# A change to a kernel

A Trainium2 kernel in raw Bass. Each change is traced through the code before it is run; then its result is given, and at the end why.

## The inputs

From the reference program:

~~~python
D_MODEL = 1024
BATCH = 1
SEQ = 512
DEPTH = 1
MEM_LEN = 256
SSM_WIDTH = 512
SSM_GROUP = 16
SSM_GROUPS = SSM_WIDTH // SSM_GROUP
SSM_STATE = 64
SSM_DT_MIN = 1e-3
SSM_DT_MAX = 1e-1
SSM_EIG_CLIP = -1e-4
N_HEADS = 16
N_KV_HEADS = 4
HEAD_DIM = 64
GQA_GROUP = N_HEADS // N_KV_HEADS
CMP_BLOCK = 32
CMP_STRIDE = 16
CMP_HIDDEN = 256
SLC_BLOCK = 64
SLC_TOP_N = 8
WINDOW = 512
Q_BLOCK = 64
SEL_BIG = 1e9
X_HEADS = 4
X_HEAD_DIM = D_MODEL // X_HEADS
D_FF = 256 * ((8 * D_MODEL + 3 * 256 - 1) // (3 * 256))
DEEPNORM_ALPHA = (2.0 * DEPTH) ** 0.25
DEEPNORM_BETA = (8.0 * DEPTH) ** -0.25
LN_EPS = 1e-5
Q_WIDTH = N_HEADS * HEAD_DIM
KV_WIDTH = 2 * N_KV_HEADS * HEAD_DIM
IN_SPLITS = (SSM_WIDTH, Q_WIDTH, KV_WIDTH, KV_WIDTH, KV_WIDTH, 3 * N_HEADS, 2 * D_MODEL)
IN_WIDTH = sum(IN_SPLITS)
kernel_name = "hybrid_s5_nsa_deepnorm_layer"
~~~

The reference program's inputs, by name, type and shape:

~~~text
x: float32 [1, 512, 1024]
mem: float32 [1, 256, 1024]
ln_emb_g: float32 [1024]
ln_emb_b: float32 [1024]
w_in: float32 [1, 1024, 5168]
ssm_a_re: float32 [1, 32, 64]
ssm_a_im: float32 [1, 32, 64]
ssm_b_re: float32 [1, 32, 64, 16]
ssm_b_im: float32 [1, 32, 64, 16]
ssm_c_re: float32 [1, 32, 16, 64]
ssm_c_im: float32 [1, 32, 16, 64]
ssm_d: float32 [1, 512]
ssm_log_dt: float32 [1, 32]
ssm_w_glu: float32 [1, 512, 512]
ssm_b_glu: float32 [1, 512]
ssm_w_out: float32 [1, 512, 1024]
cmp_pos: float32 [1, 2, 32, 64]
cmp_w1: float32 [1, 2, 2048, 256]
cmp_b1: float32 [1, 2, 256]
cmp_w2: float32 [1, 2, 256, 64]
nsa_w_out: float32 [1, 1024, 1024]
w_out: float32 [1, 1024, 1024]
ln1_g: float32 [1, 1024]
ln1_b: float32 [1, 1024]
xattn_w_q: float32 [1, 1024, 1024]
xattn_w_kv: float32 [1, 1024, 2048]
xattn_w_o: float32 [1, 1024, 1024]
ln2_g: float32 [1, 1024]
ln2_b: float32 [1, 1024]
ffn_w_in: float32 [1, 1024, 5632]
ffn_w_out: float32 [1, 2816, 1024]
ln3_g: float32 [1, 1024]
ln3_b: float32 [1, 1024]
~~~

## The kernel

This version passes the check below. Parts that the changes do not touch are left out, as marked.

~~~python
import math
from contextlib import ExitStack
import concourse.bass as bass
from concourse import mybir
ALU = mybir.AluOpType
ACT = mybir.ActivationFunctionType
AX = mybir.AxisListType
F32 = mybir.dt.float32
F32R = mybir.dt.float32r
P = 128
D = 1024
T = 512
KT = D // P
MEM = 256
NG, GC, NS = 32, 16, 64
NGP = NG // 2
# ... lines 17 to 20 left out
DFF = 2816
KF = DFF // P
XH = 4
ALPHA = 2.0 ** 0.25
EPS = 1e-5
# ... lines 26 to 34 left out
STAGES = [("gmixa", 4), ("u", 4), ("gmixb", 8), ("gmixc", 2), ("glu", 2), ("gmixd", 2), ("sso", 4), ("v", 4), ("kq", 16), ("nsa", 8), ("wout", 8),
          ("xk", 8), ("xv", 8), ("xq", 8), ("xo", 8), ("fin", 2 * KF), ("fout", KF)]
# ... lines 37 to 42 stand in the diff
def unit(u):
    return 4 * (u // 16 % 2) + u % 16 // 4, u // 2 % 2, u % 2, u // 32
# ... lines 45 to 48 left out
NBLOCKS = _at
def build(nc, I, out):
    KB = 1024
    BASE = 16512
    RG = 72 * KB
    RX = 104 * KB
    RC = 202 * KB
    def at(name, shape, off, dt=F32):
        return nc.alloc_sbuf_tensor_at(name, shape, dt, offset=BASE + int(off))
    wraw = [at(f"wraw{s}", [P, 1024], s * 4 * KB) for s in range(2)]
    whi = [at(f"whi{s}", [P, 1024], (8 + s * 4) * KB, F32R) for s in range(2)]
    wlo = [at(f"wlo{s}", [P, 1024], (16 + s * 4) * KB, F32R) for s in range(2)]
    hF = at("hF", [P, KT, T], 24 * KB)
    hHi = at("hHi", [P, KT, T], 40 * KB, F32R)
    hLo = at("hLo", [P, KT, T], 56 * KB, F32R)
    G = at("G", [P, 2 * KT, T], RG)
    ident = at("ident", [P, P], RC)
    mean_w = at("mean_w", [P, P], RC + 512)
    vecT = at("vecT", [P, 72], RC + 1024)
    ET = at("ET", [P, 2, 8, NGP], RC + 1536)
# ... lines 69 to 73 left out
    posT = at("posT", [P, 2, 16], c2 + 64)
    hidb = at("hidb", [P, 4], c2 + 192)
    Dcol = at("Dcol", [P, NG], c2 + 224)
# ... lines 77 to 83 left out
    bnst = at("bnst", [P, 4, 2, 6], c2 + 992)
    bnmv = at("bnmv", [P, 4, 2], c2 + 1184)
    rinv = at("rinv", [P, 4], c2 + 1216)
    xtok = at("xtok", [P, 4, D], RX + 16 * KB)
# ... lines 88 to 92 left out
    rep16 = at("rep16", [GC, 8, GC], RX + 75 * KB)
    dT = at("dT", [GC, NG], RX + 75 * KB + 512)
# ... lines 95 to 99 left out
    sp = {n: at("sp_" + n, [P, NGP], RX + 94 * KB + i * 64) for i, n in enumerate(
# ... lines 101 to 142 left out
    mHi = at("mHi", [P, KT, T], RX, F32R)
    mLo = at("mLo", [P, KT, T], RX + 16 * KB, F32R)
# ... lines 145 to 150 stand in the diff
    memF = at("memF", [P, 2, D], RX + 74 * KB)
    kxT = at("kxT", [P, KT, MEM], RX + 82 * KB)
    vx = at("vx", [P, 2, D], RX + 90 * KB)
    qx = at("qx", [P, KT, T], RG)
    xP = [at(f"xP{i}", [P, MEM], RG + (16 + i) * KB) for i in range(2)]
    xPT = [at(f"xPT{i}", [P, 2, T], RG + (18 + 4 * i) * KB) for i in range(2)]
    sHi = at("sHi", [P, KF, T], RG, F32R)
# ... lines 158 to 165 stand in the diff
        def sem(name):
            return ctx.enter_context(nc.semaphore(name))
        bank = [ctx.enter_context(nc.psum_tensor(f"bank{i}", [P, 512], F32)) for i in range(8)]
        w_landed = [sem("w_landed0"), sem("w_landed1")]
# ... lines 170 to 176 stand in the diff
        pool_step = sem("pool_step")
        rep_ready, dt_ready, er_ready, mag_ready = (
            sem("rep_ready"), sem("dt_ready"), sem("er_ready"), sem("mag_ready"))
        angle_ready, sin_ready, par_turned = sem("angle_ready"), sem("sin_ready"), sem("par_turned")
        var0_ready, sd0_ready, xn_ready, h0_turned = (
            sem("var0_ready"), sem("sd0_ready"), sem("xn_ready"), sem("h0_turned"))
        hf0_ready = sem("hf0_ready")
        vec_turned, vec_ready, dcol_done = sem("vec_turned"), sem("vec_ready"), sem("dcol_done")
# ... lines 185 to 208 left out
        mu_ready, xc_ready, sq_ready, var_done, var_ready, sd_ready, nrm_ready, hf_ready = (
            sem("mu_ready"), sem("xc_ready"), sem("sq_ready"), sem("var_done"), sem("var_ready"),
            sem("sd_ready"), sem("nrm_ready"), sem("hf_ready"))
        mem_turned, memhi_ready, memlo_ready, xv_ready = (
            sem("mem_turned"), sem("memhi_ready"), sem("memlo_ready"), sem("xv_ready"))
        xs_done, xmax_ready, xexp_done, xp_ready, xt_done, xpt_ready, xo_done, xohi_ready, xolo_ready = (
            sem("xs_done"), sem("xmax_ready"), sem("xexp_done"), sem("xp_ready"), sem("xt_done"),
# ... lines 216 to 223 stand in the diff
            "ffn_w_in", "ffn_w_out")}
        def rows(w):
            return w.rearrange("(k p) n -> p k n", p=P)
        TD = {"sso": 2, "kq": 10, "nsa": 26, "wout": 34, "xk": 42, "xq": 50, "xo": 58, "fout": 66}
# ... lines 228 to 235 stand in the diff
                for half in range(2):
                    sp_.dma_start(dst[half], src[half]).then_inc(w_landed[s], 16)
# ... lines 238 to 257 left out
            column_tiles("gmixa", 4, w_in, C_GM)
            for b in range(4):
                load(BLOCKS["u"] + b, b % 2, *by_k(b % 2, rows(w_in)[:, 2 * b:2 * b + 2, C_U:C_U + 512]))
            column_tiles("gmixb", 8, w_in, C_GM + 4 * P)
# ... lines 262 to 275 left out
            column_tiles("wout", 8, wX["w_out"], 0)
            column_tiles("xk", 8, wX["xattn_w_kv"], 0)
            row_tiles("xv", 8, wX["xattn_w_kv"], D)
            column_tiles("xq", 8, wX["xattn_w_q"], 0)
            column_tiles("xo", 8, wX["xattn_w_o"], 0)
            b0 = BLOCKS["fin"]
            with sp_.Fori(0, KF) as i:
# ... lines 283 to 293 stand in the diff
            for i, name in enumerate(("ssm_a_re", "ssm_a_im")):
                act.dma_start(araw[i][:, :, :], I[name][0].rearrange("(g q) n -> g q n", q=2)).then_inc(par_landed, 16)
            for r0, name in ((0, "ln_emb_g"), (8, "ln_emb_b"), (16, "ln1_g"), (24, "ln1_b"), (32, "ln2_g"),
                             (40, "ln2_b"), (48, "ln3_g"), (56, "ln3_b")):
                v = I[name] if name.startswith("ln_emb") else I[name][0]
                act.dma_start(vrows[r0:r0 + 8, :], v.rearrange("(k p) -> k p", p=P)).then_inc(vec_landed, 16)
            act.dma_start(vrows[64:68, :], I["ssm_b_glu"][0].rearrange("(k p) -> k p", p=P)).then_inc(vec_landed, 16)
# ... lines 301 to 310 left out
            def split(b, s, pair=None):
                if pair is None:
                    pair = b // 2
                act.wait_ge(w_landed[s], pair * 32 + 32)
                if not (isinstance(b, int) and b < 2):
                    act.wait_ge(w_used, b - 1)
                act.activation(whi[s][:, :], wraw[s][:, :], ACT.Copy).then_inc(w_hi_ready, 1)
            def splits_ahead(b0, s, i):
                split(i * 2 + (b0 + s + 1), (s + 1) % 2, i + (b0 // 2 + s))
            def o_hi(a, g):
                a.wait_ge(pv_done, 16 * (g + 1))
                a.activation(hHi[:, 4 * (g % 2):4 * (g % 2) + 4, g // 2 * P:(g // 2 + 1) * P],
                             bank[4 + g % 2][:, :].rearrange("p (k n) -> p k n", k=4), ACT.Copy).then_inc(ohi_ready, 1)
            def xo_hi(a, h):
# ... lines 325 to 349 stand in the diff
            for k in range(KT):
                act.wait_ge(hf0_ready, k + 1)
                act.activation(hHi[:, k, :], hF[:, k, :], ACT.Copy).then_inc(hhi_ready, 1)
            def mixer_gates(name, first, loop):
                b0 = BLOCKS[name]
                with act.Fori(0, loop) as i:
                    for s in range(2):
                        splits_ahead(b0, s, i)
                        act.wait_ge(w_used, i * 2 + (b0 + s + 1))
                        act.activation(G[:, i * 2 + (first + s), :], bank[s][:, :], ACT.Sigmoid).then_inc(tile_act, 1)
# ... lines 360 to 366 stand in the diff
                split(BLOCKS["u"] + b + 1, (b + 1) % 2)
            act.wait_ge(u1_ready, 1)
            act.wait_ge(o_ready, 2)
            act.wait_ge(pw_ready, 1)
            for half in range(2):
                act.dma_start(U8[:, :, 4 * half:4 * half + 4, :], U1[half:P:2, :, :, :]).then_inc(u1_moved, 16)
# ... lines 373 to 438 left out
            for u in range(UNITS + PV):
                if u < UNITS:
# ... lines 441 to 443 left out
                    act.activation(Sr[u % 8][:, 0:n], Sr[u % 8][:, 0:n], ACT.Exp, bias=nmax[:, u % 8:u % 8 + 1],
                                   scale=-1.0, accum_out=sums[:, qi % 2, 1 + br, h:h + 1]).then_inc(exp_done, 1)
# ... lines 446 to 458 left out
            for stage in ("nsa", "wout"):
                b0 = BLOCKS[stage]
                if stage == "wout":
                    for j in range(4):
                        act.wait_ge(mem_turned, j + 1)
                        act.activation(memHi[:, 2 * j:2 * j + 2, :], bank[2 + j][:, :].rearrange(
                            "p (k n) -> p k n", k=2), ACT.Copy).then_inc(memhi_ready, 1)
                with act.Fori(0, 4) as i:
                    for s in range(2):
                        splits_ahead(b0, s, i)
# ... lines 469 to 475 stand in the diff
                    splits_ahead(b0, s, i)
            act.wait_ge(var_ready, 1)
# ... lines 478 to 484 stand in the diff
                    splits_ahead(b0, s, i)
# ... lines 486 to 495 left out
            b0 = BLOCKS["xo"]
# ... lines 497 to 517 stand in the diff
            with act.Fori(1, KF // 2 - 1) as i:
# ... lines 519 to 532 stand in the diff
            def link(ins):
                steps[0] += 1
                ins.then_inc(pool_step, 1)
                pool.wait_ge(pool_step, steps[0])
# ... lines 537 to 544 left out
            def lo(b, s):
                pool.wait_ge(w_hi_ready, b + 1)
                pool.tensor_tensor(wlo[s][:, :], wraw[s][:, :], whi[s][:, :].bitcast(F32), ALU.subtract).then_inc(
# ... lines 548 to 553 stand in the diff
            for k in range(KT):
                h_lo(k, 0)
            lo(1, 1)
            pool.wait_ge(h0_turned, KT)
# ... lines 558 to 598 left out
            lo(BLOCKS["fin"] + 1, 1)
# ... lines 600 to 605 stand in the diff
            def link(ins):
                steps[0] += 1
                ins.then_inc(dve_step, 1)
                dve.wait_ge(dve_step, steps[0])
            def tt(o, a, b, op):
                return dve.tensor_tensor(o, a, b, op)
            dve.memset(nmax[:, :], 0.0).then_inc(tile_act, 2)
            dve.memset(cmax[:, :], 0.0).then_inc(tile_dve, 2)
            dve.memset(xmax[:, :], 0.0).then_inc(sf_ready, 2)
            for h in range(NH):
                half, m = slice(64 * (h % 2), 64 * (h % 2) + 64), h // 2
                dve.memset(slope_row[:, h:h + 1], SLOPES[h])
                last = dve.memset(qscale[half, m:m + 1], HD ** -0.5 / SLOPES[h])
# ... lines 619 to 624 stand in the diff
            dve.tensor_copy(v["aim"], bank[6][:, NGP:2 * NGP])
            link(dve.tensor_copy(v["dt"], bank[6][:, 2 * NGP:3 * NGP]))
            tt(v["er"], v["are"], v["dt"], ALU.mult).then_inc(er_ready, 1)
# ... lines 628 to 631 left out
                link(dve.scalar_tensor_tensor(out=v["th"], in0=v["k"], scalar=-part, in1=v["th"], op0=ALU.mult, op1=ALU.add))
            dve.tensor_scalar(v["th"], v["th"], 3.1415925, -3.1415925, ALU.min, ALU.max).then_inc(angle_ready, 1)
# ... lines 634 to 636 left out
            link(dve.tensor_scalar(v["s2"], v["s2"], -2.0, 1.0, ALU.mult, ALU.add))
# ... lines 638 to 674 left out
            cmul(ET, 2, 2, ET, 0, power(ET, 1))
# ... lines 676 to 704 stand in the diff
                dve.wait_ge(ct_turned, ri + 1)
                for q in range(2):
                    last = dve.tensor_copy(Ct[64 * q:64 * q + 64, ri, :, :], bank[4 + ri][:, :].rearrange(
                        "p (g q c) -> p q g c", q=2, c=GC)[64 * q:64 * q + 64, q])
# ... lines 709 to 901 left out
            with dve.Fori(0, 4) as i:
                for s in range(2):
                    dve.wait_ge(w_used, i * 2 + (b0 + s + 1))
                    tt(mF[s][:, :], bank[s][:, :], G[:, i * 2 + (s + KT), :], ALU.mult).then_inc(tile_dve, 1)
                    dve.wait_ge(tile_dve, i * 2 + (TD["nsa"] + s + 1))
                    tt(mF[s][:, :], mF[s][:, :], G[:, i * 2 + s, :], ALU.add).then_inc(mf_ready, 1)
                    dve.wait_ge(mhi_ready, i * 2 + (s + 1))
                    tt(mLo[:, i * 2 + s, :], mF[s][:, :], mHi[:, i * 2 + s, :].bitcast(F32), ALU.subtract).then_inc(
                        mlo_ready, 1)
            for j in range(4):
# ... lines 912 to 943 stand in the diff
                    last = dve.tensor_copy(vx[:, a, 512 * half:512 * half + 512], bank[2 + 2 * a + half][:, :])
            last.then_inc(xv_ready, 1)
            b0 = BLOCKS["xq"]
            with dve.Fori(0, 4) as i:
                for s in range(2):
                    dve.wait_ge(w_used, i * 2 + (b0 + s + 1))
# ... lines 950 to 957 left out
            for n in range(NX + 3):
# ... lines 959 to 969 left out
                if 0 <= c < NX:
# ... lines 971 to 974 left out
                    dve.tensor_copy(xPT[h % 2][:, :, P * qi:P * qi + P], bank[4 + c % 2][:, 0:MEM].rearrange(
# ... lines 976 to 984 stand in the diff
                    dve.wait_ge(w_used, i * 4 + (b0 + 2 * t + 2))
                    dve.wait_ge(sg_ready, i * 2 + (t + 1))
                    tt(sF[t][:, :], sg[t][:, :], bank[2 * t + 1][:, :], ALU.mult).then_inc(sf_ready, 1)
# ... lines 988 to 1002 stand in the diff
                return pe.matmul(o, w, a, start=start, stop=stop)
            def mm3(o, w_hi, w_lo, a_hi, a_lo, start, stop):
# ... lines 1005 to 1022 stand in the diff
            for i in range(3):
                last = pe.transpose(bank[6][:, NGP * i:NGP * i + NGP], araw[i][:, :, :].rearrange("g q n -> g (q n)"),
                                    ident[0:NGP, 0:NGP])
            last.then_inc(par_turned, 1)
            pe.wait_ge(vec_landed, 16 * 12)
# ... lines 1028 to 1031 left out
            last.then_inc(vec_turned, 1)
            pe.wait_ge(xn_ready, 4)
            for k in range(KT):
# ... lines 1035 to 1041 stand in the diff
            mm(bank[6][:, 0:NG], rep16[:, :, :].rearrange("p j c -> p (j c)"), dT[:, :], True, True).then_inc(dcol_done, 1)
            pe.wait_ge(c_landed, 64)
            for ri in range(2):
                for t in range(4):
# ... lines 1046 to 1053 stand in the diff
                pe.wait_ge(w_lo_ready, BLOCKS["u"] + b + 1)
                for kk in range(2):
                    k = 2 * b + kk
                    w = slice(512 * kk, 512 * kk + 512)
                    for r in range(4):
                        a_hi, a_lo = hHi[:, k, r:T:4], hLo[:, k, r:T:4]
# ... lines 1060 to 1086 left out
            for j in range(4):
                for gp in range(8 * (j % 2), 8 * (j % 2) + 8):
                    for q in range(2):
# ... lines 1090 to 1096 stand in the diff
                if q >= 2:
                    pe.wait_ge(y_ready, 2 * (q - 1))
                for e in range(8):
                    g = 8 * q + e
                    gp, half = g // 2, slice(64 * (g % 2), 64 * (g % 2) + 64)
# ... lines 1102 to 1190 left out
            for u in range(UNITS + PV):
                if u < UNITS:
# ... lines 1193 to 1195 left out
                    half, kv = slice(64 * e, 64 * e + 64), m // 2
# ... lines 1197 to 1239 left out
            for j in range(4):
                for kk in range(2):
                    for a in range(2):
                        c = 256 * kk + P * a
                        last = pe.transpose(bank[2 + j][:, c:c + P], memF[:, a, P * (2 * j + kk):P * (2 * j + kk) + P],
                                            ident[:, :])
# ... lines 1246 to 1263 stand in the diff
            for k in range(KT):
                s = k % 2
                pe.wait_ge(w_lo_ready, BLOCKS["xv"] + k + 1)
                for a in range(2):
                    tok = slice(P * a, P * a + P)
                    for half in range(2):
                        w = slice(512 * half, 512 * half + 512)
# ... lines 1271 to 1278 stand in the diff
            for n in range(NX + 3):
                if n < NX:
# ... lines 1281 to 1296 left out
                if n % 4 == 2 and n >= 6:
# ... lines 1298 to 1302 left out
                    for dt in range(2):
                        for kt in range(2):
                            c0 = 256 * h + P * dt
                            last = mm(bank[6 + dt][:, :], vx[:, kt, c0:c0 + P], xPT[h % 2][:, kt, :], kt == 0, kt == 1)
# ... lines 1307 to 1352 stand in the diff
        'ffn_w_in', 'ffn_w_out', 'ln3_g', 'ln3_b']
# ... lines 1354 to 1367 left out
~~~

## The check

Each version is built for the chip and then run in the instruction-level simulator with its race detector on. The run must end, and the outputs must be finite and agree with the reference within bounds. A version can fail by a data race, a semaphore race, a deadlock, NaN or inf, wrong values, a read of memory that it has not written, or a refusal by the build. The simulator fills memory that was never written with NaN and refuses most reads of bytes that still belong to an earlier tile.

## Change 1, to the kernel above

~~~diff
--- before.py
+++ after.py
@@ -37,6 +37,7 @@
 BLOCKS = {}
 UNITS = 4 * NH * 2
 SCORE_BANKS = (0, 1, 6)
+LAST_ORDER = (0, 2, 4, 6, 1, 3, 5, 7)
 TURN, PV = 5, 7
 O_STEP = 8
 CMP_SCORE, CMP_EXP, CMP_SUM, CMP_TURN, CMP_COPY = 16, 19, 21, 25, 26
@@ -145,6 +146,7 @@
     mF = [at(f"mF{i}", [P, T], RX + (32 + 2 * i) * KB) for i in range(2)]
     xc = at("xc", [P, KT, T], RX + 36 * KB)
     rstd = at("rstd", [P, T], RX + 52 * KB)
+    hsum = at("hsum", [P, T], RX + 54 * KB)
     sq = at("sq", [P, KT, T], RG)
     memHi = at("memHi", [P, KT, MEM], RX + 58 * KB, F32R)
     memLo = at("memLo", [P, KT, MEM], RX + 66 * KB, F32R)
@@ -158,8 +160,11 @@
     sLo = at("sLo", [P, KF, T], RG + 44 * KB, F32R)
     sg = [at(f"sg{i}", [P, T], RX + (56 + 2 * i) * KB) for i in range(2)]
     sF = [at(f"sF{i}", [P, T], RX + (60 + 2 * i) * KB) for i in range(2)]
-    xc3 = at("xc3", [P, KT, T], RX + 64 * KB)
-    rstd3 = at("rstd3", [P, T], RX + 80 * KB)
+    row3 = [at(f"row3{i}", [P, D], RX + (64 + 4 * i) * KB) for i in range(2)]
+    st3 = at("st3", [P, 4, 2, 6], RX + 72 * KB)
+    mv3 = at("mv3", [P, 4, 2], RX + 72 * KB + 192)
+    sd3 = at("sd3", [P, 4], RX + 72 * KB + 224)
+    shift3 = at("shift3", [P, 4], RX + 72 * KB + 256)
     otok = [at(f"otok{i}", [P, D], (40 + 4 * i) * KB) for i in range(4)]
     ctx = ExitStack()
     with ctx:
@@ -170,7 +175,8 @@
         w_hi_ready, w_lo_ready, w_used = sem("w_hi_ready"), sem("w_lo_ready"), sem("w_used")
         tile_act, tile_dve = sem("tile_act"), sem("tile_dve")
         hhi_ready, hlo_ready = sem("hhi_ready"), sem("hlo_ready")
-        x_landed, par_landed, vec_landed = sem("x_landed"), sem("par_landed"), sem("vec_landed")
+        x_landed = [sem(f"x_landed{a}") for a in range(4)]
+        par_landed, vec_landed = sem("par_landed"), sem("vec_landed")
         b_landed, c_landed, w1_landed = sem("b_landed"), sem("c_landed"), sem("w1_landed")
         xc_landed, mem_landed, u1_moved = sem("xc_landed"), sem("mem_landed"), sem("u1_moved")
         ident_ready, pool_const, dve_step = sem("ident_ready"), sem("pool_const"), sem("dve_step")
@@ -216,8 +222,11 @@
             sem("xpt_ready"), sem("xo_done"), sem("xohi_ready"), sem("xolo_ready"))
         sg_ready, sf_ready, shi_ready, slo_ready, fout_done = (
             sem("sg_ready"), sem("sf_ready"), sem("shi_ready"), sem("slo_ready"), sem("fout_done"))
-        out_turned, out_copied_a, out_copied_d, out_stored = (
-            sem("out_turned"), sem("out_copied_a"), sem("out_copied_d"), sem("out_stored"))
+        hsum_ready, last_ready, tok_turned, row3_landed = (
+            sem("hsum_ready"), sem("last_ready"), sem("tok_turned"), sem("row3_landed"))
+        var3_ready, sd3_ready, shift3_ready, norm3_done, gain3_done = (
+            sem("var3_ready"), sem("sd3_ready"), sem("shift3_ready"), sem("norm3_done"), sem("gain3_done"))
+        out_ready, out_stored = [sem("out_ready0"), sem("out_ready1")], sem("out_stored")
         block = ctx.enter_context(nc.Block())
         w_in, wX = I["w_in"][0], {k: I[k][0] for k in (
             "ssm_w_glu", "ssm_w_out", "nsa_w_out", "w_out", "xattn_w_q", "xattn_w_kv", "xattn_w_o",
@@ -228,8 +237,8 @@
         TD_END = 74
         @block.sync
         def _(sp_):
-            xt = I["x"][0].rearrange("(a p) n -> p a n", p=P)
-            sp_.dma_start(xtok[:, :, :], xt).then_inc(x_landed, 16)
+            for a in range(4):
+                sp_.dma_start(xtok[:, a, :], I["x"][0, a * P:(a + 1) * P, :]).then_inc(x_landed[a], 16)
             def load(b, s, dst, src):
                 if not (isinstance(b, int) and b < 2):
                     sp_.wait_ge(w_lo_ready, b - 1)
@@ -283,11 +292,12 @@
                 for s in range(2):
                     load(i * 2 + (b0 + s), s, *by_k(s, rows(wX["ffn_w_in"])[:, :, bass.ds(i * P + s * DFF, P)]))
             row_tiles("fout", KF, wX["ffn_w_out"], 0)
-            for tt in range(4):
-                sp_.wait_ge(out_copied_a, tt + 1)
-                sp_.wait_ge(out_copied_d, tt + 1)
-                sp_.dma_start(out[0, tt * P:(tt + 1) * P, :], otok[tt][:, :]).then_inc(out_stored, 16)
-            sp_.wait_ge(out_stored, 64)
+            for a in range(4):
+                for half in range(2):
+                    sp_.wait_ge(out_ready[half], a + 1)
+                    c = slice(512 * half, 512 * half + 512)
+                    sp_.dma_start(out[0, a * P:(a + 1) * P, c], otok[a][:, c]).then_inc(out_stored, 16)
+            sp_.wait_ge(out_stored, 8 * 16)
         @block.scalar
         def _(act):
             act.dma_start(ldt[:, :], I["ssm_log_dt"][0].rearrange("(g q) -> g q", q=2)).then_inc(par_landed, 16)
@@ -325,25 +335,16 @@
                 for dt in range(2):
                     a.wait_ge(xo_done, 2 * h + dt + 1)
                     a.activation(mHi[:, 2 * h + dt, :], bank[6 + dt][:, :], ACT.Copy).then_inc(xohi_ready, 1)
-            def squares(a, n, centred):
+            def squares(a, n):
                 for m in range(KT):
                     a.wait_ge(xc_ready, KT * (n - 1) + m + 1)
-                    a.activation(sq[:, m, :], centred[:, m, :], ACT.Square).then_inc(sq_ready, 1)
-            def affine(a, n, m, centred, col):
-                c = KT * (n - 1) + m
-                a.wait_ge(nrm_ready, c + 1)
-                a.activation(hF[:, m, :], centred[:, m, :], ACT.Identity, scale=vecT[:, col + m:col + m + 1],
-                             bias=vecT[:, col + 8 + m:col + 9 + m]).then_inc(hf_ready, 1)
-                if n < 3:
-                    a.wait_ge(hf_ready, c + 1)
-                    a.activation(hHi[:, m, :], hF[:, m, :], ACT.Copy).then_inc(hhi_ready, 1)
+                    a.activation(sq[:, m, :], xc[:, m, :], ACT.Square).then_inc(sq_ready, 1)
+            def h_hi(a, n, m, col):
+                a.wait_ge(nrm_ready, KT * (n - 1) + m + 1)
+                a.activation(hHi[:, m, :], xc[:, m, :], ACT.Identity, scale=vecT[:, col + m:col + m + 1],
+                             bias=vecT[:, col + 8 + m:col + 9 + m]).then_inc(hhi_ready, 1)
             act.wait_ge(par_landed, 48)
             act.activation(araw[2][:, :, :], ldt[:, :, None].to_broadcast([NGP, 2, NS]), ACT.Exp).then_inc(dt_ready, 1)
-            act.wait_ge(er_ready, 1)
-            act.activation(sp["er"][:, :], sp["er"][:, :], ACT.Exp).then_inc(mag_ready, 1)
-            act.wait_ge(angle_ready, 1)
-            act.activation(sp["s"][:, :], sp["th"][:, :], ACT.Sin).then_inc(sin_ready, 1)
-            act.activation(sp["s2"][:, :], sp["th"][:, :], ACT.Sin, scale=0.5).then_inc(sin_ready, 1)
             act.wait_ge(var0_ready, 1)
             act.activation(rinv[:, :], rinv[:, :], ACT.Sqrt).then_inc(sd0_ready, 1)
             split(0, 0)
@@ -360,7 +361,14 @@
             def gate_tile(b, t):
                 act.wait_ge(w_used, b + 1)
                 act.activation(G[:, t, :], bank[t % 2][:, :], ACT.Sigmoid).then_inc(tile_act, 1)
-            for t in range(4):
+            split(1, 1)
+            act.wait_ge(er_ready, 1)
+            act.activation(sp["er"][:, :], sp["er"][:, :], ACT.Exp).then_inc(mag_ready, 1)
+            act.wait_ge(angle_ready, 1)
+            act.activation(sp["s"][:, :], sp["th"][:, :], ACT.Sin).then_inc(sin_ready, 1)
+            act.activation(sp["s2"][:, :], sp["th"][:, :], ACT.Sin, scale=0.5).then_inc(sin_ready, 1)
+            gate_tile(0, 0)
+            for t in range(1, dict(STAGES)["gmixa"]):
                 split(t + 1, (t + 1) % 2)
                 gate_tile(t, t)
             for b in range(4):
@@ -469,7 +477,7 @@
                         if stage == "nsa":
                             act.wait_ge(mf_ready, i * 2 + (s + 1))
                             act.activation(mHi[:, i * 2 + s, :], mF[s][:, :], ACT.Copy).then_inc(mhi_ready, 1)
-            squares(act, 1, xc)
+            squares(act, 1)
             b0 = BLOCKS["xk"]
             with act.Fori(0, 4) as i:
                 for s in range(2):
@@ -478,7 +486,7 @@
             act.activation(rstd[:, :], rstd[:, :], ACT.Sqrt).then_inc(sd_ready, 1)
             for b in range(8):
                 split(BLOCKS["xv"] + b + 1, (b + 1) % 2)
-                affine(act, 1, b, xc, 16)
+                h_hi(act, 1, b, 16)
             b0 = BLOCKS["xq"]
             with act.Fori(0, 4) as i:
                 for s in range(2):
@@ -497,21 +505,35 @@
             with act.Fori(0, 4) as i:
                 for s in range(2):
                     splits_ahead(b0, s, i)
-            squares(act, 2, xc)
+            squares(act, 2)
             act.wait_ge(var_ready, 2)
             act.activation(rstd[:, :], rstd[:, :], ACT.Sqrt).then_inc(sd_ready, 1)
             for m in range(KT):
-                affine(act, 2, m, xc, 32)
+                h_hi(act, 2, m, 32)
+            for i, name in enumerate(("ln3_g", "ln3_b")):
+                act.dma_start(row3[i][:, :], I[name][0:1, :].to_broadcast([P, D])).then_inc(row3_landed, 16)
             b0 = BLOCKS["fin"]
-            with act.Fori(0, KF // 2) as i:
+            def gate_split(i, t):
+                split(i * 4 + (b0 + 2 * t + 1), 1, i * 2 + (b0 // 2 + t))
+            def hidden_hi(i, t, which):
+                act.wait_ge(sf_ready, i * 2 + (t + 3))
+                act.activation(sHi[:, i * 2 + t, :], sF[which][:, :], ACT.Copy).then_inc(shi_ready, 1)
+            def silu(i, t):
+                split(i * 4 + (b0 + 2 * t + 2), 0, i * 2 + (b0 // 2 + t + 1))
+                act.wait_ge(w_used, i * 4 + (b0 + 2 * t + 1))
+                act.wait_ge(sf_ready, i * 2 + (t + 1))
+                act.activation(sg[t][:, :], bank[2 * t][:, :], ACT.Silu).then_inc(sg_ready, 1)
+            gate_split(0, 0)
+            silu(0, 0)
+            gate_split(0, 1)
+            hidden_hi(0, 0, 0)
+            silu(0, 1)
+            with act.Fori(1, KF // 2) as i:
                 for t in range(2):
-                    for s in range(2):
-                        split(i * 4 + (b0 + 2 * t + s + 1), (s + 1) % 2, i * 2 + (b0 // 2 + t + s))
-                    act.wait_ge(w_used, i * 4 + (b0 + 2 * t + 1))
-                    act.wait_ge(sf_ready, i * 2 + (t + 1))
-                    act.activation(sg[t][:, :], bank[2 * t][:, :], ACT.Silu).then_inc(sg_ready, 1)
-                    act.wait_ge(sf_ready, i * 2 + (t + 3))
-                    act.activation(sHi[:, i * 2 + t, :], sF[t][:, :], ACT.Copy).then_inc(shi_ready, 1)
+                    gate_split(i, t)
+                    hidden_hi(i, t - 1, (t - 1) % 2)
+                    silu(i, t)
+            hidden_hi(KF // 2 - 1, 1, 1)
             b0 = BLOCKS["fout"]
             for s in range(2):
                 splits_ahead(b0, s, 0)
@@ -519,14 +541,13 @@
                 for s in range(2):
                     splits_ahead(b0, s, i)
             split(NBLOCKS - 1, 1)
-            squares(act, 3, xc3)
-            act.wait_ge(var_ready, 3)
-            act.activation(rstd3[:, :], rstd3[:, :], ACT.Sqrt).then_inc(sd_ready, 1)
-            for m in range(KT):
-                affine(act, 3, m, xc3, 48)
-            for tt in range(4):
-                act.wait_ge(out_turned, 2 * tt + 1)
-                act.activation(otok[tt][:, 0:512], bank[2 * (tt % 2)][:, :], ACT.Copy).then_inc(out_copied_a, 1)
+            for a in range(4):
+                act.wait_ge(var3_ready, a + 1)
+                act.activation(sd3[:, a:a + 1], sd3[:, a:a + 1], ACT.Sqrt).then_inc(sd3_ready, 1)
+            for a in range(4):
+                act.wait_ge(shift3_ready, a + 1)
+                act.activation(otok[a][:, 0:512], bank[2 * a][:, :], ACT.Identity, scale=sd3[:, a:a + 1],
+                               bias=shift3[:, a:a + 1]).then_inc(norm3_done, 1)
         @block.gpsimd
         def _(pool):
             steps = [0]
@@ -548,6 +569,8 @@
                     w_lo_ready, 1)
             def h_lo(m, count):
                 pool.wait_ge(hhi_ready, count + m + 1)
+                if count:
+                    pool.wait_ge(hf_ready, count - KT + m + 1)
                 pool.tensor_tensor(hLo[:, m, :], hF[:, m, :], hHi[:, m, :].bitcast(F32), ALU.subtract).then_inc(
                     hlo_ready, 1)
             lo(0, 0)
@@ -600,6 +623,10 @@
             with pool.Fori(BLOCKS["fin"] // 2 + 1, NBLOCKS // 2) as i:
                 for s in range(2):
                     lo(i * 2 + s, s)
+            for a in range(4):
+                pool.wait_ge(gain3_done, a + 1)
+                pool.tensor_tensor(otok[a][:, 0:512], otok[a][:, 0:512], row3[1][:, 0:512], ALU.add).then_inc(
+                    out_ready[0], 1)
         @block.vector
         def _(dve):
             steps = [0]
@@ -619,6 +646,29 @@
             link(last)
             dve.wait_ge(ident_ready, 1)
             dve.tensor_copy(rep16[:, :, :], ident[0:GC, None, 0:GC].to_broadcast([GC, 8, GC])).then_inc(rep_ready, 1)
+            for a in range(4):
+                dve.wait_ge(x_landed[a], 16)
+                for half in range(2):
+                    last = dve.bn_stats(bnst[:, a, half, :], xtok[:, a, 512 * half:512 * half + 512])
+            link(last)
+            for a in range(4):
+                last = dve.bn_aggr(bnmv[:, a, :], bnst[:, a, :, :])
+            link(last)
+            dve.tensor_scalar(rinv[:, :], bnmv[:, :, 1], EPS, None, ALU.add).then_inc(var0_ready, 1)
+            dve.wait_ge(sd0_ready, 1)
+            link(dve.reciprocal(rinv[:, :], rinv[:, :]))
+            for a in range(4):
+                dve.tensor_scalar(xtok[:, a, :], xtok[:, a, :], bnmv[:, a, 0:1], rinv[:, a:a + 1],
+                                  ALU.subtract, ALU.mult).then_inc(xn_ready, 1)
+            dve.wait_ge(vec_turned, 1)
+            dve.tensor_copy(dT[:, :], bank[7][0:GC, 128:128 + NG])
+            dve.tensor_copy(posT[:, :, :], bank[7][:, 160:192].rearrange("p (z r) -> p z r", z=2))
+            dve.tensor_copy(vecT[:, :], bank[7][:, 0:72]).then_inc(vec_ready, 1)
+            dve.wait_ge(vec_ready, 1)
+            for k in range(KT):
+                dve.wait_ge(h0_turned, k + 1)
+                dve.tensor_scalar(hF[:, k, :], bank[2 + k % 2][:, :], vecT[:, k:k + 1], vecT[:, 8 + k:9 + k],
+                                  ALU.mult, ALU.add).then_inc(hf0_ready, 1)
             v = {n: t[:, :] for n, t in sp.items()}
             dve.wait_ge(par_turned, 1)
             dve.tensor_scalar(v["are"], bank[6][:, 0:NGP], -1e-4, None, ALU.min)
@@ -676,29 +726,6 @@
             cmul(ET, 4, 4, ET, 0, power(ET, 3))
             dve.tensor_scalar(LN[:, :, :, :], LP[:, :, :, :], -1.0, None, ALU.mult)
             dve.memset(sums[:, :, :, :], 0.0)
-            dve.wait_ge(x_landed, 16)
-            for a in range(4):
-                for half in range(2):
-                    last = dve.bn_stats(bnst[:, a, half, :], xtok[:, a, 512 * half:512 * half + 512])
-            link(last)
-            for a in range(4):
-                last = dve.bn_aggr(bnmv[:, a, :], bnst[:, a, :, :])
-            link(last)
-            dve.tensor_scalar(rinv[:, :], bnmv[:, :, 1], EPS, None, ALU.add).then_inc(var0_ready, 1)
-            dve.wait_ge(sd0_ready, 1)
-            link(dve.reciprocal(rinv[:, :], rinv[:, :]))
-            for a in range(4):
-                dve.tensor_scalar(xtok[:, a, :], xtok[:, a, :], bnmv[:, a, 0:1], rinv[:, a:a + 1],
-                                  ALU.subtract, ALU.mult).then_inc(xn_ready, 1)
-            dve.wait_ge(vec_turned, 1)
-            dve.tensor_copy(dT[:, :], bank[7][0:GC, 128:128 + NG])
-            dve.tensor_copy(posT[:, :, :], bank[7][:, 160:192].rearrange("p (z r) -> p z r", z=2))
-            dve.tensor_copy(vecT[:, :], bank[7][:, 0:72]).then_inc(vec_ready, 1)
-            dve.wait_ge(vec_ready, 1)
-            for k in range(KT):
-                dve.wait_ge(h0_turned, k + 1)
-                dve.tensor_scalar(hF[:, k, :], bank[k % 2][:, :], vecT[:, k:k + 1], vecT[:, 8 + k:9 + k],
-                                  ALU.mult, ALU.add).then_inc(hf0_ready, 1)
             dve.wait_ge(dcol_done, 1)
             dve.tensor_copy(Dcol[:, :], bank[6][:, 0:NG])
             for ri in range(2):
@@ -912,32 +939,41 @@
                 dve.wait_ge(memhi_ready, j + 1)
                 tt(memLo[:, 2 * j:2 * j + 2, :], bank[2 + j][:, :].rearrange("p (k n) -> p k n", k=2),
                    memHi[:, 2 * j:2 * j + 2, :].bitcast(F32), ALU.subtract).then_inc(memlo_ready, 1)
-            def residual(name):
+            def residual(name, n):
                 b0 = BLOCKS[name]
+                dve.memset(hsum[:, :], 0.0).then_inc(hsum_ready, 1)
                 with dve.Fori(0, 4) as i:
                     for s in range(2):
                         dve.wait_ge(w_used, i * 2 + (b0 + s + 1))
                         dve.scalar_tensor_tensor(out=hF[:, i * 2 + s, :], in0=hF[:, i * 2 + s, :], scalar=ALPHA,
                                                  in1=bank[s][:, :], op0=ALU.mult, op1=ALU.add).then_inc(tile_dve, 1)
-            def centre(n, centred):
+                        dve.wait_ge(tile_dve, i * 2 + (TD[name] + s + 1))
+                        dve.wait_ge(hsum_ready, i * 2 + (9 * (n - 1) + s + 1))
+                        tt(hsum[:, :], hsum[:, :], hF[:, i * 2 + s, :], ALU.add).then_inc(hsum_ready, 1)
+            def centre(n):
                 dve.wait_ge(mu_ready, n)
                 for m in range(KT):
-                    tt(centred[:, m, :], hF[:, m, :], bank[6][:, :], ALU.subtract).then_inc(xc_ready, 1)
-            def scale(n, centred, rs):
+                    tt(xc[:, m, :], hF[:, m, :], bank[6][:, :], ALU.subtract).then_inc(xc_ready, 1)
+            def scale(n, col):
                 dve.wait_ge(var_done, n)
-                dve.tensor_scalar(rs[:, :], bank[7][:, :], EPS, None, ALU.add).then_inc(var_ready, 1)
+                dve.tensor_scalar(rstd[:, :], bank[7][:, :], EPS, None, ALU.add).then_inc(var_ready, 1)
                 dve.wait_ge(sd_ready, n)
-                link(dve.reciprocal(rs[:, :], rs[:, :]))
-                for m in range(KT):
-                    tt(centred[:, m, :], centred[:, m, :], rs[:, :], ALU.mult).then_inc(nrm_ready, 1)
-            residual("wout")
-            centre(1, xc)
+                link(dve.reciprocal(rstd[:, :], rstd[:, :]))
+                for m in range(KT + 1):
+                    if m < KT:
+                        tt(xc[:, m, :], xc[:, m, :], rstd[:, :], ALU.mult).then_inc(nrm_ready, 1)
+                    if m >= 1:
+                        dve.wait_ge(nrm_ready, KT * (n - 1) + m)
+                        dve.tensor_scalar(hF[:, m - 1, :], xc[:, m - 1, :], vecT[:, col + m - 1:col + m],
+                                          vecT[:, col + 7 + m:col + 8 + m], ALU.mult, ALU.add).then_inc(hf_ready, 1)
+            residual("wout", 1)
+            centre(1)
             b0 = BLOCKS["xk"]
             with dve.Fori(0, 4) as i:
                 for s in range(2):
                     dve.wait_ge(w_used, i * 2 + (b0 + s + 1))
                     dve.tensor_copy(kxT[:, i * 2 + s, :], bank[s][:, 0:MEM]).then_inc(tile_dve, 1)
-            scale(1, xc, rstd)
+            scale(1, 16)
             dve.wait_ge(w_used, BLOCKS["xv"] + 8)
             for a in range(2):
                 for half in range(2):
@@ -976,9 +1012,9 @@
                         "p (k n) -> p k n", k=2)).then_inc(xpt_ready, 1)
                 if n % 4 == 2 and n >= 6:
                     xo_lo(n // 4 - 1)
-            residual("xo")
-            centre(2, xc)
-            scale(2, xc, rstd)
+            residual("xo", 2)
+            centre(2)
+            scale(2, 32)
             b0 = BLOCKS["fin"]
             with dve.Fori(0, KF // 2) as i:
                 for t in range(2):
@@ -988,15 +1024,32 @@
                     dve.wait_ge(shi_ready, i * 2 + (t + 1))
                     tt(sLo[:, i * 2 + t, :], sF[t][:, :], sHi[:, i * 2 + t, :].bitcast(F32), ALU.subtract).then_inc(
                         slo_ready, 1)
-            dve.wait_ge(fout_done, 1)
-            for m in range(KT):
+            for i, m in enumerate(LAST_ORDER):
+                dve.wait_ge(fout_done, i + 1)
                 dve.scalar_tensor_tensor(out=hF[:, m, :], in0=hF[:, m, :], scalar=ALPHA, in1=bank[m][:, :],
-                                         op0=ALU.mult, op1=ALU.add).then_inc(tile_dve, 1)
-            centre(3, xc3)
-            scale(3, xc3, rstd3)
+                                         op0=ALU.mult, op1=ALU.add).then_inc(last_ready, 1)
+            dve.wait_ge(tok_turned, 1)
             for a in range(4):
-                dve.wait_ge(out_turned, 2 * a + 2)
-                dve.tensor_copy(otok[a][:, 512:1024], bank[2 * (a % 2) + 1][:, :]).then_inc(out_copied_d, 1)
+                dve.bn_stats(st3[:, a, 0, :], bank[2 * a][:, :])
+            for a in range(4):
+                dve.wait_ge(tok_turned, a + 2)
+                link(dve.bn_stats(st3[:, a, 1, :], bank[2 * a + 1][:, :]))
+                link(dve.bn_aggr(mv3[:, a, :], st3[:, a, :, :]))
+                dve.tensor_scalar(sd3[:, a:a + 1], mv3[:, a, 1:2], EPS, None, ALU.add).then_inc(var3_ready, 1)
+            for a in range(4):
+                dve.wait_ge(sd3_ready, a + 1)
+                link(dve.reciprocal(sd3[:, a:a + 1], sd3[:, a:a + 1]))
+                dve.tensor_scalar(shift3[:, a:a + 1], mv3[:, a, 0:1], sd3[:, a:a + 1], -1.0, ALU.mult, ALU.mult).then_inc(
+                    shift3_ready, 1)
+            dve.wait_ge(row3_landed, 32)
+            for a in range(4):
+                second = otok[a][:, 512:1024]
+                link(dve.scalar_tensor_tensor(out=second, in0=bank[2 * a + 1][:, :], scalar=mv3[:, a, 0:1],
+                                              in1=row3[0][:, 512:1024], op0=ALU.subtract, op1=ALU.mult))
+                dve.scalar_tensor_tensor(out=second, in0=second, scalar=sd3[:, a:a + 1], in1=row3[1][:, 512:1024],
+                                         op0=ALU.mult, op1=ALU.add).then_inc(out_ready[1], 1)
+                dve.wait_ge(norm3_done, a + 1)
+                tt(otok[a][:, 0:512], otok[a][:, 0:512], row3[0][:, 0:512], ALU.mult).then_inc(gain3_done, 1)
         @block.tensor
         def _(pe):
             def mm(o, w, a, start, stop):
@@ -1005,18 +1058,24 @@
                 mm(o, w_hi, a_hi, start, False)
                 mm(o, w_hi, a_lo, False, False)
                 return mm(o, w_lo, a_hi, False, stop)
-            def tile_stage(name, a_hi, a_lo, freed, base, n=T):
+            def tile_stage(name, a_hi, a_lo, freed, base, n=T, made=None):
                 b0 = BLOCKS[name]
-                count = dict(STAGES)[name]
-                with pe.Fori(0, count // 2) as i:
+                def tile(i, s, made):
+                    pe.wait_ge(w_lo_ready, i * 2 + (b0 + s + 1))
+                    pe.wait_ge(freed, i * 2 + (base + s - 1))
+                    for k in range(KT):
+                        if made:
+                            pe.wait_ge(made[0], made[1] + k + 1)
+                        w = slice(P * k, P * k + P)
+                        last = mm3(bank[s][:, 0:n], whi[s][:, w], wlo[s][:, w], a_hi[:, k, :], a_lo[:, k, :],
+                                   k == 0, k == KT - 1)
+                    last.then_inc(w_used, 1)
+                if made:
+                    tile(0, 0, made)
+                    tile(0, 1, None)
+                with pe.Fori(int(bool(made)), dict(STAGES)[name] // 2) as i:
                     for s in range(2):
-                        pe.wait_ge(w_lo_ready, i * 2 + (b0 + s + 1))
-                        pe.wait_ge(freed, i * 2 + (base + s - 1))
-                        for k in range(KT):
-                            w = slice(P * k, P * k + P)
-                            last = mm3(bank[s][:, 0:n], whi[s][:, w], wlo[s][:, w], a_hi[:, k, :], a_lo[:, k, :],
-                                       k == 0, k == KT - 1)
-                        last.then_inc(w_used, 1)
+                        tile(i, s, None)
             pe.wait_ge(ident_ready, 1)
             pe.wait_ge(par_landed, 48)
             pe.wait_ge(dt_ready, 1)
@@ -1035,7 +1094,7 @@
                 if k >= 2:
                     pe.wait_ge(hf0_ready, k - 1)
                 for a in range(4):
-                    last = pe.transpose(bank[k % 2][:, P * a:P * a + P], xtok[:, a, P * k:P * k + P], ident[:, :])
+                    last = pe.transpose(bank[2 + k % 2][:, P * a:P * a + P], xtok[:, a, P * k:P * k + P], ident[:, :])
                 last.then_inc(h0_turned, 1)
             pe.wait_ge(vec_ready, 1)
             pe.wait_ge(rep_ready, 1)
@@ -1046,8 +1105,7 @@
                     last = pe.transpose(bank[4 + ri][:, P * t:P * t + P], Craw[:, ri, t, :, :].rearrange("p d n -> p (d n)"),
                                         ident[:, :])
                 last.then_inc(ct_turned, 1)
-            pe.wait_ge(hlo_ready, KT)
-            tile_stage("gmixa", hHi, hLo, tile_act, 2)
+            tile_stage("gmixa", hHi, hLo, tile_act, 2, made=(hlo_ready, 0))
             pe.wait_ge(ct_ready, 2)
             for b in range(4):
                 s = b % 2
@@ -1090,7 +1148,7 @@
                         last = mm(bank[2 + j][64 * q:64 * q + 64, NCH * (gp % 8):NCH * (gp % 8) + NCH],
                                   Wst[:, j // 2, gp, 64 * q:64 * q + 64], UT[:, 2 * gp + q, :], True, True)
                 last.then_inc(s_done, 1)
-            tile_stage("gmixb", hHi, hLo, tile_act, 2 + 4)
+            tile_stage("gmixb", hHi, hLo, tile_act, 2 + dict(STAGES)["gmixa"])
             pe.wait_ge(scan_done, 1)
             pe.wait_ge(m_moved, 16 * (CH - 1))
             for q in range(4):
@@ -1246,18 +1304,16 @@
                 last.then_inc(mem_turned, 1)
             pe.wait_ge(mlo_ready, KT)
             tile_stage("wout", mHi, mLo, tile_dve, TD["wout"])
-            def mean(n, residual_tiles):
+            def mean(n):
                 pe.wait_ge(pool_const, 1)
-                pe.wait_ge(tile_dve, residual_tiles)
-                for m in range(KT):
-                    last = mm(bank[6][:, :], mean_w[:, :], hF[:, m, :], m == 0, m == KT - 1)
-                last.then_inc(mu_ready, 1)
+                pe.wait_ge(hsum_ready, 9 * n)
+                mm(bank[6][:, :], mean_w[:, :], hsum[:, :], True, True).then_inc(mu_ready, 1)
             def variance(n):
                 for m in range(KT):
                     pe.wait_ge(sq_ready, KT * (n - 1) + m + 1)
                     last = mm(bank[7][:, :], mean_w[:, :], sq[:, m, :], m == 0, m == KT - 1)
                 last.then_inc(var_done, 1)
-            mean(1, TD["xk"])
+            mean(1)
             pe.wait_ge(memlo_ready, 4)
             tile_stage("xk", memHi, memLo, tile_dve, TD["xk"], MEM)
             variance(1)
@@ -1271,8 +1327,7 @@
                         last = mm3(bank[2 + 2 * a + half][:, :], memHi[:, k, tok], memLo[:, k, tok], whi[s][:, w],
                                    wlo[s][:, w], k == 0, k == KT - 1)
                 last.then_inc(w_used, 1)
-            pe.wait_ge(hlo_ready, 2 * KT)
-            tile_stage("xq", hHi, hLo, tile_dve, TD["xq"])
+            tile_stage("xq", hHi, hLo, tile_dve, TD["xq"], made=(hlo_ready, KT))
             pe.wait_ge(xv_ready, 1)
             pe.wait_ge(tile_dve, TD["xo"])
             NX = 4 * XH
@@ -1307,46 +1362,54 @@
                         last.then_inc(xo_done, 1)
             pe.wait_ge(xolo_ready, KT)
             tile_stage("xo", mHi, mLo, tile_dve, TD["xo"])
-            mean(2, TD["fout"])
+            mean(2)
             variance(2)
-            pe.wait_ge(hlo_ready, 3 * KT)
             b0 = BLOCKS["fin"]
-            with pe.Fori(0, KF // 2) as i:
+            def gate_up(i, t, made):
+                pe.wait_ge(sf_ready, i * 2 + (t + 1))
+                for s in range(2):
+                    pe.wait_ge(w_lo_ready, i * 4 + (b0 + 2 * t + s + 1))
+                    for k in range(KT):
+                        if made and s == 0:
+                            pe.wait_ge(hlo_ready, 2 * KT + k + 1)
+                        w = slice(P * k, P * k + P)
+                        last = mm3(bank[2 * t + s][:, :], whi[s][:, w], wlo[s][:, w], hHi[:, k, :], hLo[:, k, :],
+                                   k == 0, k == KT - 1)
+                    last.then_inc(w_used, 1)
+            gate_up(0, 0, True)
+            gate_up(0, 1, False)
+            with pe.Fori(1, KF // 2) as i:
                 for t in range(2):
-                    pe.wait_ge(sf_ready, i * 2 + (t + 1))
-                    for s in range(2):
-                        pe.wait_ge(w_lo_ready, i * 4 + (b0 + 2 * t + s + 1))
-                        for k in range(KT):
-                            w = slice(P * k, P * k + P)
-                            last = mm3(bank[2 * t + s][:, :], whi[s][:, w], wlo[s][:, w], hHi[:, k, :], hLo[:, k, :],
-                                       k == 0, k == KT - 1)
-                        last.then_inc(w_used, 1)
+                    gate_up(i, t, False)
             pe.wait_ge(slo_ready, KF)
             b0 = BLOCKS["fout"]
-            def down(k, s, start, stop, done):
+            def down(k, s, start):
                 pe.wait_ge(w_lo_ready, k + (b0 + 1))
                 for m in range(KT):
                     w = slice(P * m, P * m + P)
-                    last = mm3(bank[m][:, :], whi[s][:, w], wlo[s][:, w], sHi[:, k, :], sLo[:, k, :], start, stop)
-                last.then_inc(done, 1)
+                    last = mm3(bank[m][:, :], whi[s][:, w], wlo[s][:, w], sHi[:, k, :], sLo[:, k, :], start, False)
+                last.then_inc(w_used, 1)
             for s in range(2):
-                down(s, s, s == 0, False, w_used)
+                down(s, s, s == 0)
             with pe.Fori(1, KF // 2 - 1) as i:
                 for s in range(2):
-                    down(i * 2 + s, s, False, False, w_used)
-            down(KF - 2, 0, False, False, w_used)
-            down(KF - 1, 1, False, True, fout_done)
-            mean(3, TD_END)
-            variance(3)
-            pe.wait_ge(hf_ready, 3 * KT)
+                    down(i * 2 + s, s, False)
+            down(KF - 2, 0, False)
+            pe.wait_ge(w_lo_ready, NBLOCKS)
+            for m in LAST_ORDER:
+                w = slice(P * m, P * m + P)
+                mm3(bank[m][:, :], whi[1][:, w], wlo[1][:, w], sHi[:, KF - 1, :], sLo[:, KF - 1, :], False, True).then_inc(
+                    fout_done, 1)
+            for m in (0, 2, 1, 3):
+                pe.wait_ge(last_ready, max(4, LAST_ORDER.index(m) + 1))
+                for a in range(4):
+                    last = pe.transpose(bank[2 * a][:, P * m:P * m + P], hF[:, m, P * a:P * a + P], ident[:, :])
+            last.then_inc(tok_turned, 1)
+            pe.wait_ge(last_ready, KT)
             for a in range(4):
-                for half in range(2):
-                    if a >= 2:
-                        pe.wait_ge(out_copied_d if half else out_copied_a, a - 1)
-                    for kk in range(4):
-                        last = pe.transpose(bank[2 * (a % 2) + half][:, P * kk:P * kk + P],
-                                            hF[:, 4 * half + kk, P * a:P * a + P], ident[:, :])
-                    last.then_inc(out_turned, 1)
+                for m in range(4):
+                    last = pe.transpose(bank[2 * a + 1][:, P * m:P * m + P], hF[:, 4 + m, P * a:P * a + P], ident[:, :])
+                last.then_inc(tok_turned, 1)
 _INS = ['x', 'mem', 'ln_emb_g', 'ln_emb_b', 'w_in', 'ssm_a_re', 'ssm_a_im', 'ssm_b_re', 'ssm_b_im', 'ssm_c_re',
         'ssm_c_im', 'ssm_d', 'ssm_log_dt', 'ssm_w_glu', 'ssm_b_glu', 'ssm_w_out', 'cmp_pos', 'cmp_w1', 'cmp_b1',
         'cmp_w2', 'nsa_w_out', 'w_out', 'ln1_g', 'ln1_b', 'xattn_w_q', 'xattn_w_kv', 'xattn_w_o', 'ln2_g', 'ln2_b',
~~~

### Trace

1. The diff, in order.
- `LAST_ORDER`; `hsum` at RX+54 KB (2 KB); `row3` (RX+64..72), `st3`, `mv3`, `sd3`, `shift3` (in RX+72..73), replacing `xc3` and `rstd3`.
- `x_landed` becomes four semaphores; tail semaphores are replaced.
- sync: `x` in four DMAs; output in eight half-row DMAs.
- scalar: `h_hi` replaces `affine`; the `er` and `sin` activations move behind the hHi loop and `split(1, 1)`; fin loop is skewed; new tail.
- gpsimd: `h_lo` also waits `hf_ready`; tail adds of `row3[1]`.
- vector: the layer-0 normalisation, vecT and hF block moves ahead of the `par_turned` block; hF reads `bank[2 + k % 2]`; `residual` sums into `hsum`; `scale` writes hF; new tail.
- tensor: `tile_stage` gets `made`; h0 transposes go to banks 2 and 3; `mean` uses `hsum`; `gate_up`; last-block order; tail transposes.

2. New addresses. `hsum` ends at 56 KB, where `sg` starts, and `rstd` ends at 54 KB. `row3` and `st3` lie over memHi (58..74 with memLo); the last reader of those is the xv stage on TensorE. The row3 DMAs follow `act.wait_ge(var_ready, 2)`, behind `var_done` 2, hence behind xv. sF ends at 64 KB. This closes.

3. `x_landed`: each of the four semaphores takes 16 from one DMA, and `dve.wait_ge(x_landed[a], 16)` needs the full count. The Trainium skill's DMA page warns against two in-flight DMAs sharing a count; one per slice avoids that. Closed.

4. Does `hsum_ready` count right? For n=1 the memset gives 1; i=0, s=0 waits 0+0+1=1 and yields 2; i=3, s=1 waits 8 and yields 9; `pe.wait_ge(hsum_ready, 9 * n)` is 9. For n=2 the memset gives 10, the first wait is 10, the last result 18. `tile_dve` waits: TD["wout"]=34, first STT yields 35 and the wait is 35; the last is 42. The second memset follows `mu_ready` 1, so TensorE has read `hsum`. Closed.

5. `scale`: at loop m the wait is `nrm_ready` 8(n-1)+m, which covers tile m-1; bias index col+7+m equals col+8+(m-1). `h_lo` waits `hf_ready` m+1 for count 8 and 8+m+1 for count 16, the counts that tile gives. ScalarE and VectorE only read xc together. Closed.

6. The moved vector block, traced with its bank 6 neighbours. TensorE order, from printed lines:
- `pe.transpose(bank[6][:, NGP * i:NGP * i + NGP], araw[i]...)` fills columns 0..47, then `par_turned`;
- vec transposes, `pe.wait_ge(xn_ready, 4)`, the h0 loop, with k=7 waiting `hf0_ready` 6;
- `pe.wait_ge(vec_ready, 1)`, `pe.wait_ge(rep_ready, 1)`;
- `mm(bank[6][:, 0:NG], rep16..., dT..., True, True)` writes columns 0..31 on all 128 partitions.

VectorE order before the change: `dve.wait_ge(par_turned, 1)`, the reads of `bank[6][:, 0:NGP]`, `[NGP:2 * NGP]`, `[2 * NGP:3 * NGP]`, and only much later the vecT copy that raises `vec_ready`. Thus `vec_ready` carried the order "parameters read before the dcol matmul writes bank 6".

7. Does anything carry that order after the change? VectorE now goes: rep16 copy (`rep_ready`), statistics, xtok scaling (`xn_ready` 4), `vec_turned`, dT, posT, vecT (`vec_ready`), then for k in 0..7 `h0_turned` k+1 and `hf0_ready`, and only then `par_turned` and the bank 6 reads. Run by hand: at k=7 TensorE waits `hf0_ready` 6, transposes into bank 3 and raises `h0_turned` to 8. Its next waits, `vec_ready` 1 and `rep_ready` 1, have long been met. The dcol matmul is issued at once. Meanwhile VectorE, at k=7, needs `h0_turned` 8, writes hF[:, 7], and only then reads `bank[6][:, 0:16]` for `are` and `[16:32]` for `aim`.

The only links between the two engines here are `h0_turned` (TensorE to VectorE, before the dcol matmul), `hf0_ready` 6 (before the reads) and `vec_ready` (before the reads). None places the reads before the matmul, and none places the matmul before the reads. `par_turned` orders the reads only after the first transposes.

8. Could an omitted line hold the order? Between the h0 loop and the dcol matmul every TensorE line is printed. The omitted vec-transpose lines precede `xn_ready`; a wait there for the parameter reads would need VectorE to be past the h0 loop, which itself needs TensorE, so no such wait could be satisfied. The `er_ready` and `mag_ready` chain goes to ScalarE, not to this matmul. Is a different address enough? The columns 0..31 are the same bytes, and the Trainium skill's PSUM page says a TensorE write and a VectorE read on one bank and quadrant at once raise a collision with no arbitration. So the write and the read of the same PSUM bytes are unordered. In practice the matmul also tends to win, leaving the `dcol` result in `are` and `aim`.

9. Remaining places, briefly. Bank 2 and 3 for h0: the next hF read and transpose pair is ordered by `hf0_ready` k-1. `made` waits: `hlo_ready` 1..8 for gmixa and 9..16 for xq, weaker than the old waits, but each k is covered before its use.

ScalarE startup: `er_ready` is awaited after the hHi loop and `split(1, 1)`, and VectorE reaches the `er` multiply after its hF loop, which needs nothing from that point of ScalarE. No cycle.

Fin skew: `hidden_hi(i, -1, 1)` waits `sf_ready` 2i+2, the count after tile 2i-1 with the initial 2. Last, i=10: `hidden_hi(10, 1, 1)` waits 24 = 2+22. Closed.

10. Tail: transposes to banks 0, 2, 4, 6 wait `last_ready` 4, after VectorE has read those four; banks 1, 3, 5, 7 wait 8. `tok_turned` 1 then a+2 orders the statistics. `otok` lies over hHi, whose readers end with fin. ScalarE's `bank[2 * a]` read follows the statistics through `shift3_ready`. Closed.

11. Weighing. The single fault found is step 7: the hoist takes away the order that `vec_ready` gave for bank 6. It exists on every schedule as a missing order and is met early, before the mixer. The race detector is on, so the forecast is a data race on bank 6 between the dcol matmul and the `are`/`aim` reads; wrong values would come only behind that report.

Verdict before the run: it fails with a data race (chance of passing: 4 in 100).

### Result

The version failed with a data race.

~~~text
PsumBankConflict: PSUM bank conflict (core 0): DVE READ(bank6) and the earlier PE WRITE(bank6) both use PSUM bank 6, partitions 0-31, and nothing orders them: the earlier instruction is PE instruction #40 and engine DVE is only synchronized with PE instructions through #39.
Prior Instruction I-4764 :  PE Matmult wait:S[rep_ready]>=1 out=[dt.float32@bank6_set:[[512, 128], [1, 32]]] in=[dt.float32@dT_89_set:[[32, 16], [1, 32]], dt.float32@rep16_88_set:[[128, 16], [1, 128]]] start_tensor_calc=True stop_tensor_calc=True tile_size=(32, 128) tile_position=(0, 0)  update:S[dcol_done]++1
Current Instruction I-2615 : DVE TensorScalarPtr wait:S[par_turned]>=1 out=[dt.float32@sp_are_98_set:[[16, 128], [1, 16]]] in=[dt.float32@bank6_set:[[512, 128], [1, 16]], -0.0001] op0=AluOpType.min reverse0=False op1=AluOpType.bypass reverse1=False apply_transpose=False is_tensor_scalar_addr=False is_scalar_tensor_tensor=False is_tensor_tensor_scan=False negate_second_output=False 
~~~

## Trying a fix

Step 7 found it: PE instruction #40 is the `dcol` matmul, the current instruction is the first `are` read of `bank6`, and DVE knows PE only through #39. `er_ready` 1 follows all three parameter reads, so TensorE must await it before that matmul.

~~~diff
--- before.py
+++ after.py
@@ -1099,4 +1099,5 @@
             pe.wait_ge(vec_ready, 1)
             pe.wait_ge(rep_ready, 1)
+            pe.wait_ge(er_ready, 1)
             mm(bank[6][:, 0:NG], rep16[:, :, :].rearrange("p j c -> p (j c)"), dT[:, :], True, True).then_inc(dcol_done, 1)
             pe.wait_ge(c_landed, 64)
~~~

The new wait puts the matmul behind the `are`, `aim` and `dt` reads. No cycle appears: VectorE reaches `er` needing only `h0_turned` 8 and `par_turned`, both raised earlier by TensorE. `dcol_done` is awaited later. The main risk is left-out code: `h0_turned` and `vec_ready` no longer imply a finished parameter block, and Pool goes on after `h0_turned` 8. A second lost order there is possible, yet passing is likelier. Chance of passing: 77 in 100.

The patched version passed the check.

The pass confirms that the missing order was the fault met, and that no second one shows in this check; the patched version was not run on a chip. The wait cures the fault but gives up overlap that change 1 allowed: the C transposes and gmixa now follow the parameter reads. "must await it" is too strong: reading `bank[6]` before `vec_ready` is raised would also serve. "needing only" omits `ident_ready`, `x_landed`, `sd0_ready` and `vec_turned`, all met before `vec_ready` is raised.

## Why change 1 failed

The deciding rule is in the message: both accesses use one PSUM bank and partitions, and "nothing orders them". Before the change the parameter reads came ahead of the `vecT` copy, so `pe.wait_ge(vec_ready, 1)` also covered them.

The missing order is real on a chip too (not run). The matmul can replace the columns of `are` and `aim`, and the Trainium skill's PSUM page says that a TensorE write and a VectorE read of one bank and quadrant at once raise `PSUM_COLLISION`.

The trace in hindsight. Steps 6 and 7 decided it: they named the semaphore that used to carry the order and the pair of accesses in the message. Step 8 rightly checked that every TensorE line between the h0 loop and the matmul is printed.

Two statements are inexact. Step 7 calls three semaphores "the only links", but `xn_ready` and `rep_ready` also run from VectorE to TensorE, both raised before the reads, and `vec_turned` runs from TensorE to VectorE, raised before the matmul. Step 10 says "transposes to banks 0, 2, 4, 6 wait `last_ready` 4"; `max(4, LAST_ORDER.index(m) + 1)` gives 4 for m = 0 and 2, but 5 for m = 1 and 6 for m = 3. Both conclusions stand.

The other counts recompute: `hsum_ready` 9 and 18, `hf0_ready` 6, and `sf_ready` 24. The patched version adds only one wait at startup, so its pass settles the doubts on `hsum`, `row3` and the fin skew for this check.

To carry over. When a block that raises a semaphore is moved ahead of other accesses on its engine, list every access that the semaphore's waiter relied on it to cover, PSUM banks that are reused afterwards included.
